# Trunk block with gated mixing, banded, top-k and memory attention

A Trainium2 kernel in Tile, and a series of changes to it. Each change is traced through the code, then its result is given.

The kernel normalizes 1024 rows of `x`, transposes them on the Tensor engine, and keeps them as high and low parts in `hT`, so that `project` can form each product of up to 512 columns from three matmuls per k tile. `wblock` loads a weight block, by default into `"raw"`, and splits it into two tiles, of tag `"w"` for a full 128-column block; accumulators live in the PSUM tags `"pp"`, `"qk"`, `"pt"` and `"pv"`, which share eight banks. Index heads build `score`, a generator searches for the top-k threshold and writes masks, and attention items are woven with that generator by `weave` and `Filler`. Attention values are kept as three bfloat16 parts per head, multiplied by `pv_mm`, summed in `normalized`, gated, and handed to the output projection, in part through `mix_dram`. Tile derives all data ordering from the accesses and hands out the slots of each tag in the order of first writes.

## The inputs

The reference program's inputs, by name, type and shape:

~~~text
x: float32 [1, 1024, 1024]
mem: float32 [1, 256, 1024]
ln_in_g: float32 [1024]
ln_in_b: float32 [1024]
w_in: float32 [1, 1024, 3912]
b_in: float32 [1, 3912]
a_ln_g: float32 [1, 256]
a_ln_b: float32 [1, 256]
a_ws: float32 [1, 4, 128, 128]
a_bs: float32 [1, 4, 128]
b_rel: float32 [1, 4, 257]
t5_table: float32 [32, 4]
w_mem_kv: float32 [1, 1024, 512]
w_out: float32 [1, 1024, 1024]
b_out: float32 [1, 1024]
ln_g: float32 [1, 1024]
ln_b: float32 [1, 1024]
~~~

## The kernel

This version passes the check below. Parts that the changes do not touch are left out, as marked.

~~~python
import math
from contextlib import ExitStack
import numpy as np
import concourse.bass as bass
import concourse.tile as tile
from concourse import mybir
from concourse.masks import make_identity
from concourse._compat import with_exitstack
F32 = mybir.dt.float32
F32R = mybir.dt.float32r
F16 = mybir.dt.float16
BF16 = mybir.dt.bfloat16
U16 = mybir.dt.uint16
F8 = mybir.dt.int8
U32 = mybir.dt.uint32
AF = mybir.ActivationFunctionType
ALU = mybir.AluOpType
AX = mybir.AxisListType
PSUM = bass.MemoryType.PSUM
DRAM = bass.MemoryType.DRAM
P = 128
NB = 8
KT = 8
SEQ = 1024
DM = 1024
EPS = 1e-5
ALPHA = 2.0 ** 0.25
NEG = -1e30
LOW = -2e38
PSHIFT = 14.0 * math.log(2.0)
TOPK = 256
C0_FIRST, LATE = (0, 1, 6, 7, 5), "17 16 15 14 04 13 03 12 02 11 10"
HR = 2
BOOST_Q = 2000
WH = (0, 0)
MHB = 2
LAG_O = 14
OB, LB = 400, 0
LG_AT = 0
PRELOAD = (6,)
FIRST_LOADS = "mmwxgxwxx"
ML_V = (6,)
HR_V = 6
LB_V = (7, 6)
HR_S4 = 3
WO_V = 0
LAG, LAG_T, LAG_S, LAG_C = 22, 15, 4, 6
INDEX_ORDER, EARLY = "h0 q2 h1 q3 h2 h3", "a0 a1 m0 m1"
B0_ORDER, B1_ORDER, C0_PROJ = "g0 v1 g1 k0 k1", "q0 q1 k0 k1 v0 g0 v1 g1", "k0 k1 q0 q1 v0 g0 v1 g1"
RATES = (48, 64, 64, 64)
PRI = 10 ** 6
PACE = ((10,), (8,), (9,), (10,), (15,))
MASKS = (6, 7, 5), (4, 3, 2)
C1_STEPS = 40
C1_ORDER, C1_HELD, HELD_PARTS, HELD_STEPS = "k0 k1 v1 q1 v0 g1", "q0 g0", 5, 16
OUT_FROM, OUT_PER = 3, 1
S4, EV, WB, SB, BOOST = 8, 4, 5, 4, 400
TB = 4
INDEX_GROUPS = (2, 3), (4,), (5,), (6,), (7,)
BANKS = {"pp": 2, "qk": 2, "pt": 3, "pv": 1}
A_U, A_V, A_G, B_Q, B_K, B_V, B_G = 0, 256, 512, 768, 1024, 1280, 1536
C_Q, C_K, C_V, C_G, I_Q, I_K, I_W, M_Q, M_G = 1792, 2048, 2304, 2560, 2816, 3328, 3392, 3400, 3656
def f32(ap):
    return ap.bitcast(F32)
@with_exitstack
def tile_trunk(ctx, tc, x, mem, ln_in_g, ln_in_b, w_in, b_in, a_ln_g, a_ln_b, a_ws, a_bs,
               b_rel_rev, t5_table, w_mem, w_out, b_out, ln_g, ln_b, bucket1h, out):
    nc = tc.nc
    G, SP = nc.gpsimd, nc.sync
    class Engine:
        def __init__(self, engine):
            self.engine, self.after, self.last = engine, None, None
        def __getattr__(self, name):
            op = getattr(self.engine, name)
            def run(*a, **k):
                ins = op(*a, **k)
                self.last = ins.ins
                if self.after is not None:
                    tc.add_manual_dep(ins.ins, self.after.name, mybir.DependencyInfo(
                        mybir.DependencyClass.NoSync, mybir.DependencyReason.DATA), reason="filler")
                return ins
            return run
    PE, V, S = Engine(nc.tensor), Engine(nc.vector), Engine(nc.scalar)
    def run(steps):
        while True:
            try:
                next(steps)
            except StopIteration as e:
                return e.value
    cp = ctx.enter_context(tc.tile_pool(name="cp", bufs=1))
    gp = ctx.enter_context(tc.tile_pool(name="gp", bufs=1))
    ps = ctx.enter_context(tc.tile_pool(name="ps", bufs=1, space=PSUM))
    dp = ctx.enter_context(tc.tile_pool(name="dp", bufs=1, space=DRAM))
    ident = cp.tile([P, P], F32, name="ident")
    make_identity(nc, ident)
    mhalf = cp.tile([P, 1], F32, name="mhalf")
    V.memset(mhalf, -0.5)
    shift1 = cp.tile([P, 1], F32, name="shift1")
    V.memset(shift1, PSHIFT)
    one = cp.tile([P, 1], BF16, name="one")
    S.activation(one, mhalf, AF.Copy, scale=-2.0)
    def bcast(t, vec):
        n = vec.shape[-1]
        SP.dma_start(out=t, in_=bass.AP(tensor=vec.tensor, offset=vec.offset, ap=[[0, P], [1, n]]))
    def rstd_of(var, tmp):
        G.tensor_scalar(tmp, var, EPS, 0.0, ALU.add, ALU.add)
        G.tensor_tensor(tmp, tmp, mhalf, ALU.pow)
    col = {}
    cols = cp.tile([P, KT + 31], F32, name="cols")
    b_col, bias = cols[:, :KT], cols[:, KT:]
    hbias = cp.tile([P, 31], F32, name="hbias")
    spans = ((0, 26, P), (I_K, 1, 72), (M_Q, 4, P))
    for c0, n, _ in spans:
        for t in range(n):
            col[c0 + t * P] = len(col)
    def load_biases():
        rows = ev("rows")[:KT + 31, :P]
        V.memset(rows, 0.0)
        SP.dma_start(out=rows[:KT], in_=ln_in_b.rearrange("(t p) -> t p", p=P))
        for c0, n, m in spans:
            a = KT + col[c0]
            SP.dma_start(out=rows[a:a + n, :m], in_=b_in[c0:c0 + n * m].rearrange("(t p) -> t p", p=m))
        return rows
    def turn_biases(rows):
        pt = bank("pv", "bT")
        n = KT + 31
        PE.transpose(pt[:, :n], rows, ident[:n, :n])
        V.tensor_copy(cols, pt[:, :n])
        V.tensor_scalar(hbias, bias, 0.5, None, ALU.mult)
    h_dram = [dp.tile([P, DM], F32, name=f"h_dram{r}") for r in range(NB)]
    gate_dram = [[dp.tile([P, 512], F32, name=f"gate{k}_{i}") for i in range(2)] for k in range(KT)]
    mix_dram = [dp.tile([P, KT, P], F32, name=f"mix{r}") for r in range(NB)]
    rows_dram = {g: dp.tile([4, 384], F32, name=f"rows_dram{g}") for g in "BC"}
    near_dram = {g: dp.tile([P, 4, 384], F32, name=f"near_dram{g}") for g in "BC"}
    hT = [[gp.tile([P, KT, 512], F32R, tag="big", bufs=4, name=f"hT{part}{i}") for part in "hl"] for i in range(2)]
    def hh(k, a, b):
        return hT[a // 512][0][:, k, a % 512:a % 512 + b - a]
    def hl(k, a, b):
        return hT[a // 512][1][:, k, a % 512:a % 512 + b - a]
    def s4(name, dt=F32R, shape=(P, SEQ)):
        return gp.tile(list(shape), dt, tag="s4", bufs=S4, name=name)
    def small(shape, name, bufs=3):
        return gp.tile(list(shape), F32, tag=name, bufs=bufs, name=name)
    def lane(base):
        was = tc.cur_priority
        tc.cur_priority = base
        return was
    ep = ctx.enter_context(ExitStack())
    E = ep.enter_context(tc.tile_pool(name="ep", bufs=1))
    def ev(name, bufs=EV):
        return E.tile([P, 512], F32, tag="ev", bufs=bufs, name=name)
    def bank(tag, name=None):
        return ps.tile([P, 512], F32, tag=tag, bufs=BANKS[tag], name=name or tag)
    loads = []
    def wblock(w, c0, m=P, places=None):
        src = w[:, c0:c0 + m].rearrange("(k p) c -> p k c", p=P)
        if places:
            raws = [gp.tile([P, 4, P], F32, tag=tag, bufs=bufs, name="raw") for tag, bufs in places]
            for q in range(2):
                loads.append(SP.dma_start(out=raws[q], in_=src[:, 4 * q:4 * q + 4]).ins)
        else:
            raw = E.tile([P, KT, P], F32, tag="raw", bufs=2, name="raw")
            loads.append(SP.dma_start(out=raw[:, :, :m], in_=src).ins)
            raws = [raw[:, 4 * q:4 * q + 4, :m] for q in range(2)]
        ts = []
        if m < P:
            narrow = [gp.tile([P, 2, KT // 2, m], F32R, tag=tag, bufs=1, name="wnar") for tag in ("planes", "score6")]
        for q in range(2):
            t = E.tile([P, 2, 4, P], F32R, tag="w", bufs=WB, name="wblk") if m == P else narrow[q]
            r = raws[q]
            if WH[0] <= len(loads) < WH[1]:
                G.tensor_scalar(t[:, 0], r, 1.0, 0.0, ALU.mult, ALU.add)
            else:
                S.activation(t[:, 0], r, AF.Copy)
            (V if len(loads) < 3 else G).tensor_sub(t[:, 1], r, f32(t[:, 0]))
            ts.append(t)
        return ts
    def project(t, a, b, m=P, hi=hh, lo=hl, tag="pp"):
        acc = bank(tag, "acc")
        for k in range(KT):
            wh, wl = t[k // 4][:, 0, k % 4, :m], t[k // 4][:, 1, k % 4, :m]
            PE.matmul(acc[:m, :b - a], wh, hi(k, a, b), start=(k == 0), stop=False)
            PE.matmul(acc[:m, :b - a], wh, lo(k, a, b), start=False, stop=False)
            PE.matmul(acc[:m, :b - a], wl, hi(k, a, b), start=False, stop=(k == KT - 1))
            yield
        return acc
    HALVES = ((0, 512), (512, 1024))
    def silu_of(acc, bcol):
        hb = hbias[:, bcol:bcol + 1]
        xh, t = ev("xh"), ev("t")
        S.activation(xh, acc, AF.Identity, bias=hb, scale=0.5)
        S.activation(t, acc, AF.Tanh, bias=hb, scale=0.5)
        V.scalar_tensor_tensor(t, t, 1.0, xh, ALU.add, ALU.mult)
        return t
    def gelu_of(acc, bcol):
        xh, t = ev("xh"), ev("t")
        S.activation(xh, acc, AF.Identity, bias=hbias[:, bcol:bcol + 1], scale=0.5)
        S.activation(t, xh, AF.Square)
        G.tensor_scalar(t, t, 4 * 0.044715, 1.0, ALU.mult, ALU.add)
        G.tensor_mul(t, t, xh)
        S.activation(t, t, AF.Tanh, scale=2.0 * math.sqrt(2.0 / math.pi))
        V.scalar_tensor_tensor(t, t, 1.0, xh, ALU.add, ALU.mult)
        return t
    def v_parts(vT, dst, nblk, tag="pp"):
        pt = bank(tag, "vt")
        for j in range(nblk):
            PE.transpose(pt[:, j * P:(j + 1) * P], vT[:, j * P:(j + 1) * P], ident)
        src = pt[:, :nblk * P].rearrange("p (r h d) -> p r h d", r=nblk, h=2)
        res = ev("vr")
        rest = res[:, :nblk * P].rearrange("p (r h d) -> p r h d", r=nblk, h=2)
        S.activation(dst[:, :, :, 0, :], src, AF.Copy)
        V.tensor_sub(rest, src, dst[:, :, :, 0, :])
        S.activation(dst[:, :, :, 1, :], rest, AF.Copy)
        G.tensor_sub(dst[:, :, :, 2, :], rest, dst[:, :, :, 1, :])
    def two_heads(q, k, pieces):
        last = None
        for accs, c, n, qs, ks in pieces:
            for t, (x, y) in enumerate(((q[0], k[0]), (q[1], k[0]), (q[0], k[1]))):
                for odd in range(2):
                    rows = slice(64 * odd, 64 * odd + 64)
                    ins = PE.matmul(accs[odd][:, c:c + n], x[rows, qs:qs + P], y[rows, ks:ks + n],
                                    start=(t == 0), stop=(t == 2))
                    if last is not None:
                        tc.add_manual_dep(ins.ins, last.name, mybir.DependencyInfo(
                            mybir.DependencyClass.NoSync, mybir.DependencyReason.DATA), reason="in turn")
                    last = ins.ins
    def two_banks():
        return bank("qk"), bank("pt", "qk")
    def pieces_of(n):
        return {640: ((0, 384), (384, 640)), 768: ((0, 384), (384, 768)), 896: ((0, 384), (384, 896)),
                1024: ((0, 512), (512, 1024))}.get(n, ((0, n),))
    g_in = s4("g_in", F32)
    mT = [s4(f"mT{i}", F32R, (P, 4, 256)) for i in range(4)]
    def x_load(rb):
        tag = ("S", "S", "S", "S", "s4", "score7", "v3", "v3")[rb]
        xt = gp.tile([P, DM], F32, tag=tag, bufs={"S": SB, "v3": 2, "s4": S4}.get(tag, 1), name="xt")
        SP.dma_start(out=xt, in_=x[rb * P:(rb + 1) * P, :])
        return xt
    def x_rows(rb, xt):
        st = E.tile([P, 2, 6], F32, tag="st", bufs=2, name="st")
        V.bn_stats(st[:, 0], xt[:, :512])
        V.bn_stats(st[:, 1], xt[:, 512:])
        mv = E.tile([P, 2], F32, tag="mv", bufs=2, name="mv")
        V.bn_aggr(mv, st)
        rs = E.tile([P, 1], F32, tag="rs", bufs=2, name="rs")
        with tc.high_priority(offset=BOOST):
            rstd_of(mv[:, 1:2], rs)
        V.scalar_tensor_tensor(xt, xt, mv[:, 0:1], g_in, ALU.subtract, ALU.mult)
        with tc.high_priority(offset=BOOST):
            S.activation(xt, xt, AF.Copy, scale=rs)
    def x_parts(half, xts):
        high, rest = hT[half]
        for k in range(KT):
            pt = bank(("pt", "qk")[k % 2], "xT")
            for j in range(4):
                PE.transpose(pt[:, j * P:(j + 1) * P], xts[j][:, k * P:(k + 1) * P], ident)
            begin = S.activation(high[:, k, :], pt, AF.Identity, bias=b_col[:, k:k + 1])
            end = V.scalar_tensor_tensor(rest[:, k, :], pt, b_col[:, k:k + 1], f32(high[:, k, :]), ALU.add, ALU.subtract)
        return end.ins, begin.ins
    def mem_load(r):
        mt = s4("mt", F32)
        SP.dma_start(out=mt, in_=mem[r * P:(r + 1) * P, :])
        return mt
    def mem_parts(r, mt):
        for q in range(2):
            pt = bank("pt")
            for j in range(4):
                k = 4 * q + j
                PE.transpose(pt[:, j * P:(j + 1) * P], mt[:, k * P:(k + 1) * P], ident)
            src, dst = pt.rearrange("p (a b) -> p a b", a=4), slice(r * P, (r + 1) * P)
            S.activation(mT[q][:, :, dst], src, AF.Copy)
            V.tensor_sub(mT[2 + q][:, :, dst], src, f32(mT[q][:, :, dst]))
    def mhi(k, a, b):
        return mT[k // 4][:, k % 4, a:b]
    def mlo(k, a, b):
        return mT[2 + k // 4][:, k % 4, a:b]
    def gate_half(t, c0, kt, i, tag="pp"):
        acc = yield from project(t, *HALVES[i], tag=tag)
        with tc.high_priority(offset=BOOST):
            g = silu_of(acc, col[c0])
        SP.dma_start(out=gate_dram[kt][i], in_=g)
    def parts_half(t, c0, parts, a, b, boost=BOOST, tag="pp"):
        hi, lo = parts
        acc = yield from project(t, a, b, tag=tag)
        n, bc = b - a, bias[:, col[c0]:col[c0] + 1]
        with tc.high_priority(offset=boost):
            S.activation(hi[:, a:b], acc[:, :n], AF.Identity, bias=bc)
            V.scalar_tensor_tensor(lo[:, a:b], acc[:, :n], bc, f32(hi[:, a:b]), ALU.add, ALU.subtract)
    farB = cp.tile([P, 384], BF16, name="farB")
    V.memset(farB, 0.0)
    V.memset(farB[64:128, 0:64], NEG)
    xts, mts, w_kv = [], [], []
    for what in FIRST_LOADS:
        if what == "x":
            xts.append(x_load(len(xts)))
        if what == "m":
            mts.append(mem_load(len(mts)))
        if what == "w":
            w_kv.append(wblock(w_mem, len(w_kv) * P))
        if what == "g":
            bcast(g_in, ln_in_g)
    rows = load_biases()
    for r in range(2):
        mem_parts(r, mts[r])
    turn_biases(rows)
    for rb in range(4):
        x_rows(rb, xts[rb])
    def kv_of_mem(i):
        t = ev("kv")
        for pair in range(2):
            acc = run(project(w_kv[2 * i + pair], 0, 256, P, mhi, mlo))
            S.activation(t[:, pair * 256:pair * 256 + 256], acc[:, :256], AF.Copy)
        return t
    for pair in range(2):
        w_kv.append(wblock(w_mem, 256 + pair * P, places=((("jk", 1), ("vt", 1)), (("near", 2), ("near", 2)))[pair]))
    xts += [x_load(rb) for rb in range(4, NB)]
    km = kv_of_mem(0)
    first_half = x_parts(0, xts)
    vm = kv_of_mem(1)
    wik = wblock(w_in, I_K, 72)
    wmg = wblock(w_in, M_G)
    ikh = s4("ikh")
    ikl = s4("ikl")
    iwT = s4("iwT", F32)
    def ik_half(a, b):
        acc = run(project(wik, a, b, 72))
        bk = col[I_K]
        with tc.high_priority(offset=BOOST):
            for lo in (0, 64):
                S.activation(ikh[lo:lo + 64, a:b], acc[0:64, :], AF.Identity, bias=bias[0:64, bk:bk + 1])
            S.activation(iwT[64:72, a:b], acc[64:72, :], AF.Identity, bias=bias[64:72, bk:bk + 1])
            for lo in (0, 64):
                V.scalar_tensor_tensor(ikl[lo:lo + 64, a:b], acc[0:64, :], bias[0:64, bk:bk + 1],
                                       f32(ikh[0:64, a:b]), ALU.add, ALU.subtract)
    ik_half(0, 512)
    for rb in range(4, NB):
        with tc.issue_after(first_half[0]) if rb > 5 else ExitStack():
            x_rows(rb, xts[rb])
    run(gate_half(wmg, M_G, 6, 0, "pv"))
    second_half = x_parts(1, xts[4:])
    v3m_t = s4("v3m", BF16, (P, 2048))
    v3m = [v3m_t[:, 768 * i:768 * i + 768].rearrange("p (r h t d) -> p r h t d", r=2, h=2, t=3) for i in range(2)]
    for pair in range(2):
        v_parts(vm[:, pair * 256:pair * 256 + 256], v3m[pair], 2)
    ik_half(512, 1024)
    run(gate_half(wmg, M_G, 6, 1, "pv"))
    iw = cp.tile([P, NB, 8], F32, name="iw")
    km_t = s4("km", F32R, (P, 2, 2, 256))
    kmem = [(km_t[:, 0, i, :], km_t[:, 1, i, :]) for i in range(2)]
    with tc.issue_after(second_half[0]), tc.issue_after(second_half[1]):
        S.activation(km_t[:, 0], km.rearrange("p (i n) -> p i n", i=2), AF.Copy)
        V.tensor_sub(km_t[:, 1], km.rearrange("p (i n) -> p i n", i=2), f32(km_t[:, 0]))
    def near_table(g, t):
        SP.dma_start(out=rows_dram[g], in_=t)
        SP.dma_start(out=near_dram[g], in_=rows_dram[g].unsqueeze(0).to_broadcast([P, 4, 384]))
    def table_loads():
        rev, oh = ev("rev")[:4, :257], ev("oh")[:32, :384]
        tab = E.tile([32, 4], F32, name="tab")
        SP.dma_start(out=rev, in_=b_rel_rev)
        SP.dma_start(out=oh, in_=bucket1h)
        SP.dma_start(out=tab, in_=t5_table)
        return rev, oh, tab
    def tables(rev, oh, tab):
        nbt = ev("nbt")[:4, :384]
        V.memset(nbt, 0.0)
        V.tensor_scalar(nbt[:, 127:383], rev[:, 0:256], rev[:, 0:1], 8.0, ALU.subtract, ALU.mult)
        near_table("B", nbt)
        ptc = bank("pv", "oh")
        PE.matmul(ptc[:4, :384], tab, oh, start=True, stop=True)
        nct = ev("nct")[:4, :384]
        V.tensor_copy(nct, ptc[:4, :384])
        near_table("C", nct)
    RBS = list(range(2, NB))
    score = {rb: gp.tile([P, (rb + 1) * P], F32, name=f"score{rb}", tag=f"score{rb}") for rb in RBS}
    def iq_tile(j):
        t = wblock(w_in, I_Q + j * P)
        q = [s4("iqh"), s4("iql")]
        for a, b in ((256, 512), (512, 1024)):
            run(parts_half(t, I_Q + j * P, q, a, b, BOOST_Q, "pv" if b > 512 and j > 1 else "pp"))
        return q
    def index_heads(j, q):
        for rbs in INDEX_GROUPS:
            rs = {rb: [gp.tile([P, 1024], F32, tag="S", bufs=SB, name="relu") for _ in range(2)] for rb in rbs}
            pieces = [(rb, a, b, two_banks()) for rb in rbs for a, b in pieces_of((rb + 1) * P)]
            two_heads(q, (ikh, ikl), [(accs, 0, b - a, rb * P, a) for rb, a, b, accs in pieces])
            for rb, a, b, accs in pieces:
                for odd in range(2):
                    S.activation(rs[rb][odd][:, a:b], accs[odd][:, :b - a], AF.Relu, scale=0.125)
            for rb in rbs:
                n = (rb + 1) * P
                for odd in range(2):
                    h = 2 * j + odd
                    r = rs[rb][odd]
                    if h == 0:
                        V.tensor_scalar(score[rb], r[:, :n], iw[:, rb, h:h + 1], None, ALU.mult)
                    else:
                        V.scalar_tensor_tensor(score[rb], r[:, :n], iw[:, rb, h:h + 1], score[rb], ALU.mult, ALU.add)
    def gelu_half(t, c0, i):
        acc = yield from project(t, *HALVES[i])
        with tc.high_priority(offset=BOOST):
            return gelu_of(acc, col[c0])
    def gate_of_a(p):
        wu, wg = wblock(w_in, A_U + p * P), wblock(w_in, A_G + p * P)
        for i in range(2):
            u = yield from gelu_half(wu, A_U + p * P, i)
            acc = yield from project(wg, *HALVES[i], tag="pv")
            with tc.high_priority(offset=BOOST):
                g = silu_of(acc, col[A_G + p * P])
                G.tensor_mul(u, u, g)
            SP.dma_start(out=gate_dram[p][i], in_=u)
# ... lines 411 to 422 left out
    def gates_of(order):
        for what, j in order.split():
            if what == "a":
                yield from gate_of_a(int(j))
            if what == "m":
                wg7.append(wg7[0] if wg7 else wblock(w_in, M_G + P))
                yield from gate_half(wg7[0], M_G + P, 7, int(j))
    for what, j in INDEX_ORDER.split():
# ... lines 431 to 435 left out
        run(gates_of(f"{what}{j}"))
        if what == "h" and j == 3:
            for rb in RBS:
                V.memset(score[rb][0:64, (rb + 1) * P - 64:(rb + 1) * P], LOW)
    def spread(pt, n):
        t = gp.tile([P, 10, P], F16, tag="pT", bufs=TB, name="pT")
        ph, pl = [t[:, a:a + 4].rearrange("p j q -> p (j q)") for a in (0, 4)]
        S.activation(ph[:, :n], pt[:, :n], AF.Copy)
        V.tensor_sub(pl[:, :n], pt[:, :n], ph[:, :n])
        return [ph[:, j * P:(j + 1) * P] for j in range(n // P)], [pl[:, j * P:(j + 1) * P] for j in range(n // P)]
    def turned(sc, n):
        row, nb = sc.bitcast(F16), n // P
        both = 4 * n <= 2048
        high, rest = row[:, 2 * n:3 * n], row[:, 3 * n:4 * n] if both else row[:, :n]
        G.tensor_scalar(high, sc[:, :n], 1.0, 0.0, ALU.mult, ALU.add)
        G.tensor_sub(rest, sc[:, :n], high)
        t = gp.tile([P, 10, P], F16, tag="pT", bufs=TB, name="pT")
        if both:
            SP.dma_start_transpose(out=t[:, :2 * nb, :], in_=row[:, 2 * n:4 * n])
        else:
            SP.dma_start_transpose(out=t[:, :nb, :], in_=high)
            SP.dma_start_transpose(out=t[:, nb:2 * nb, :], in_=rest)
        return [t[:, j] for j in range(nb)], [t[:, nb + j] for j in range(nb)]
    def pv_mm(pv, j, ph, pl, v3, first, last):
        PE.matmul(pv[:, j * 192:j * 192 + 192], ph, v3.rearrange("p t d -> p (t d)"),
                  start=first, stop=False)
        PE.matmul(pv[:, j * 192:j * 192 + 128], pl, v3[:, 0:2].rearrange("p t d -> p (t d)"),
                  start=False, stop=last)
    done = []
    def normalized(pv, rsum, kt):
        ri = small([P, 2], "ri")
        V.reciprocal(ri, rsum)
        o = small([P, 2, 64], "o", 2)
        done.append(V.tensor_reduce(o, pv[:, :384].rearrange("p (h t d) -> p h d t", h=2, t=3), AX.X, ALU.add).ins)
        for odd in range(2):
            S.activation(o[:, odd], o[:, odd], AF.Copy, scale=ri[:, odd:odd + 1])
        return o
    def gated(o, gate, dst):
        pt = bank("pt")
        PE.transpose(pt[:, :P], o.rearrange("p h d -> p (h d)"), ident)
        V.tensor_mul(dst, pt[:, :P], gate)
    def gate_of(kt, rb):
        t = gp.tile([P, P], F32, tag="gate", bufs=2, name="gate")
        SP.dma_start(out=t, in_=gate_dram[kt][rb // 4][:, (rb % 4) * P:(rb % 4 + 1) * P])
        return t
    def store_mix(kt, rb, t):
        SP.dma_start(out=mix_dram[rb][:, kt, :], in_=t)
    class Item:
        def __init__(self, scores, turn, values, close=None):
            self.scores, self.turn, self.values, self.close = scores, turn, values, close
    def parts_of(items):
        n = len(items)
        parts = []
        for t in range(n + 3):
            now, prev, prev2, prev3 = [items[t - d] if 0 <= t - d < n else None for d in range(4)]
            if now:
                parts.append(now.scores)
            if prev2:
                parts.append(prev2.values[-1])
            if prev:
                parts.append(prev.turn[0])
            if prev3 and prev3.close:
                parts.append(prev3.close)
            if prev:
                for turn, values in zip(prev.turn[1:], prev.values):
                    parts += [turn, values]
        return parts
    def parts_behind(items, d):
        n = len(items)
# ... lines 505 to 518 left out
        def __init__(self, steps, engines, lag, priority=None):
            self.steps, self.engines, self.lag, self.owed, self.left = steps, engines, lag, 0.0, True
            self.priority = priority
# ... lines 522 to 535 left out
        def finish(self):
            while self.left:
                self.take(1)
    def mark():
        marks.append({e: e.last for e in (PE, V, S)})
    def weave(parts, steps=None, n=0, pacing=(), lag=LAG):
        fillers = [(Filler(steps, (PE,), lag), n)] if steps else []
        for part in parts:
            part()
            mark()
            for f, n in (*fillers, *pacing):
                f.take(n / len(parts))
        for f, _ in fillers:
            f.finish()
    def mix_of_m(pair, rbs, q):
        d = {}
        def scores():
# ... lines 553 to 558 left out
            for r in range(2):
                d["rsum", r] = small([P, 2], "rsum", 5)
                sc = gp.tile([P, 1024], F32, tag="S", bufs=SB, name="sc")
# ... lines 562 to 565 left out
        def values(r):
            ph, pl = d["p", r]
            pv = bank(("pv", "pt")[r], "pv")
            for odd in range(2):
                for i in range(2):
                    pv_mm(pv, odd, ph[2 * odd + i], pl[2 * odd + i], v3m[pair][:, i, odd], i == 0, i == 1)
            d["o", r] = normalized(pv, d["rsum", r], 6)
        def close():
            for r, rb in enumerate(rbs):
                t = small([P, P], "mix", 2)
                gated(d["o", r], gate_of(6 + pair, rb), t)
                store_mix(6 + pair, rb, t)
        return Item(scores, [], [lambda: values(0), lambda: values(1)], close)
    def mix_of(kt, rb, kb0, st, near, far_of, last):
# ... lines 580 to 586 left out
        def scores():
            d["rsum"] = small([P, 2], "rsum", 5)
            d["sc"] = [gp.tile([P, 1024], F32, tag="S", bufs=SB, name="sc") for _ in range(2)]
# ... lines 590 to 612 left out
        def turn(odd, c):
            sc = d["sc"][odd]
            m = min(4, nk - c)
            pt = bank("pt")
            for j in range(m):
                PE.transpose(pt[:, j * P:(j + 1) * P], sc[:, (c + j) * P:(c + j + 1) * P], ident)
            d["p", odd, c] = spread(pt, m * P)
        def values(odd, c):
            if not odd and not c:
                d["pv"] = bank(("pv", "pt")[rb % 2 and by_dma], "pv")
            ph, pl = [part[c:] for part in d["p", odd]] if by_dma else d["p", odd, c]
            for j in range(min(4, nk - c)):
                pv_mm(d["pv"], odd, ph[j], pl[j], v3[:, kb0 + c + j, odd], c + j == 0, c + j == nk - 1)
            if odd and c == chunks[-1]:
                d["o"] = normalized(d["pv"], d["rsum"], kt)
        def close():
            last(lambda dst: gated(d["o"], gate_of(kt, rb), dst))
        steps = [(odd, c) for odd in range(2) for c in chunks]
        return [Item(scores, [] if by_dma else [lambda s=s: turn(*s) for s in steps], [lambda s=s: values(*s) for s in steps], close)]
    def queries_of_m(pair, q):
        wmq = wblock(w_in, M_Q + pair * P)
        q += [s4("mqh"), s4("mql")]
        for a, b in HALVES:
            yield from parts_half(wmq, M_Q + pair * P, q, a, b)
    def attention_of_m(pair, q):
        return parts_behind([mix_of_m(pair, (rb, rb + 1), q) for rb in range(0, NB, 2)], 1)
    atab = s4("atab", F32)
# ... lines 640 to 655 left out
    def a_norm(nat, vt):
        st = E.tile([P, 6], F32, tag="st", bufs=2, name="st")
        V.bn_stats(st, nat)
        mv = E.tile([P, 2], F32, tag="mv", bufs=2, name="mv")
        V.bn_aggr(mv, st)
        rs = E.tile([P, 1], F32, tag="rs", bufs=2, name="rs")
        rstd_of(mv[:, 1:2], rs)
        V.scalar_tensor_tensor(vt, nat, mv[:, 0:1], alg, ALU.subtract, ALU.mult)
        V.scalar_tensor_tensor(vt, vt, rs, alb, ALU.mult, ALU.add)
    def a_rows(ga):
        nat = s4("nat", F32)
        for r2 in range(2):
            pt = bank("pt", "avt")
            for r in range(2):
                for p in range(2):
                    c = (2 * r2 + r) * P
                    PE.transpose(pt[:, r * 256 + p * P:r * 256 + p * P + P], ga[p][:, c:c + P], ident)
            S.activation(nat[:, r2 * 512:r2 * 512 + 512], pt, AF.Copy)
        return nat
    gates_a = {}
    def a_norms(nat, r2):
        vts = gp.tile([P, 2, 256], F32, tag="vt", bufs=1, name="vt")
        for r in range(2):
            a_norm(nat[:, (2 * r2 + r) * 256:(2 * r2 + r + 1) * 256], vts[:, r])
        return vts
    def a_mix(vts, i, r2):
        if i not in gates_a:
            gates_a[i] = [gp.tile([P, 512], F32, tag="near", bufs=2, name="gate_a") for _ in range(2)]
# ... lines 684 to 697 left out
    def near_bias(g, pair):
        t = gp.tile([P, 2, 256], F32, tag="near", bufs=2, name=f"near{g}")
        d = near_dram[g]
        SP.dma_start(out=t, in_=bass.AP(tensor=d.tensor, offset=d.offset + 768 * pair + P - 1,
                                        ap=[[4 * 384 - 1, P], [384, 2], [1, 256]]))
        G.memset(t[0:64, :, 192:256], NEG)
        return t
    class Pair:
        def __init__(self, cq, ck, cv, cg, kt, pair, bank="pt"):
            self.c = [c + pair * P for c in (cq, ck, cv, cg)]
            self.kt, self.bank = kt + pair, bank
            self.w, self.turned = {}, []
        def weight(self, what):
            if what not in self.w:
                self.w[what] = wblock(w_in, self.c["qkvg".index(what)])
            return self.w[what]
        def piece(self, what, half):
# ... lines 715 to 726 left out
            if what == "v":
                if not hasattr(self, "v3"):
                    self.v3 = gp.tile([P, NB, 2, 3, 64], BF16, tag="v3", bufs=2, name="v3")
# ... lines 730 to 734 left out
        def turn(self):
            while self.turned:
                vT, half = self.turned.pop()
                v_parts(vT, self.v3[:, 4 * half:4 * half + 4], 4, self.bank)
        def all(self, order="q0 q1 v0 g0 v1 g1 k0 k1"):
            order = order.split()
            for i, (what, half) in enumerate(order):
                steps = self.piece(what, int(half))
                yield next(steps)
                if order[i + 1:] and order[i + 1][0] == "g":
                    self.weight("g")
                yield from steps
            self.turn()
        def stacks(self):
            return self.q, self.k, self.v3
    B = [Pair(B_Q, B_K, B_V, B_G, 2, p) for p in range(2)]
    C = [Pair(C_Q, C_K, C_V, C_G, 4, p, ("pt", "pp")[p]) for p in range(2)]
    mq = [[], []]
    ga = {}
    def gating_of_a(i, p):
        if not p:
            ga[i] = [None, None, [wblock(w_in, A_V), wblock(w_in, A_V + P)]]
        ga[i][p] = yield from gelu_half(ga[i][2][p], A_V + p * P, i)
# ... lines 758 to 769 left out
    def some(steps, n):
        for _ in range(n):
            yield next(steps)
# ... lines 773 to 791 left out
    def junk():
        return gp.tile([P, 1024], BF16, tag="jk", bufs=1, name="jk")
    NR = len(RBS)
    NV = 3
    cnt = cp.tile([P, NR], F32, name="cnt")
    sgn = cp.tile([P, NR], F32, name="sgn")
    need = cp.tile([P, NR], F32, name="need")
    nn = cp.tile([P, NR], F32, name="nn")
    n511 = cp.tile([P, NR], F32, name="n511")
    nkey = cp.tile([P, NR], F32, name="nkey")
# ... lines 802 to 806 left out
    def search():
        thr = cp.tile([P, NR], U32, name="thr")
        cand = cp.tile([P, NR], U32, name="cand")
        bit = cp.tile([P, NR], U32, name="bit")
        c = cp.tile([P, NR], F32, name="c")
        v, s = slice(0, NV), slice(NV, NR)
        hi = cp.tile([P, NV], U32, name="hi")
        lo = cp.tile([P, NV], F32, name="lo")
        plane, low = [], []
        c0 = 0
        for i in range(NV):
            n = (RBS[i] + 1) * P
            plane.append(planes[:, c0:c0 + n])
            c0 += n
            V.tensor_copy(plane[-1], score[RBS[i]].bitcast(BF16).rearrange("p (n t) -> p n t", t=2)[:, :, 1])
            low.append(score[RBS[i]].bitcast(U16).rearrange("p (n t) -> p n t", t=2)[:, :, 0])
        V.memset(thr, 0)
        V.tensor_scalar(thr[:, s], thr[:, s], 1 << 31, None, ALU.bitwise_or)
        def counts_s():
            for i in range(NV, NR):
                n = (RBS[i] + 1) * P
                S.activation(E.tile([P, 1024], F8, tag="jka", bufs=1, name="jka")[:, :n], score[RBS[i]], AF.Sign,
                             bias=f32(cand[:, i:i + 1]), accum_out=c[:, i:i + 1])
        def settle(b):
            V.tensor_tensor(bit, c, bar, ALU.is_ge)
            V.scalar_tensor_tensor(thr, bit, b, thr, ALU.logical_shift_left, ALU.bitwise_or)
# ... lines 833 to 843 left out
        for i, y in enumerate(plane):
            n = y.shape[-1]
            V.tensor_scalar(junk()[:, :n], y, f32(hi[:, i:i + 1]), None, ALU.is_gt, ALU.add, accum_out=c[:, i:i + 1])
            yield
            same = junk().bitcast(U16)[:, :n]
            V.tensor_scalar(same, y.bitcast(U16), lo[:, i:i + 1], None, ALU.is_equal)
            V.tensor_tensor(y.bitcast(U16), same, low[i], ALU.mult)
            yield
        V.tensor_sub(bar[:, v], bar[:, v], c[:, v])
# ... lines 853 to 863 left out
        t, u, d = f32(thr[:, s]), f32(cand[:, s]), c[:, s]
        V.tensor_scalar(t, t, -1.0, None, ALU.mult)
        V.tensor_scalar(d, t, 2.0 ** -126, None, ALU.is_ge)
        V.tensor_mul(t, t, d)
        V.scalar_tensor_tensor(u, t, 1.25 * 2.0 ** -24, t, ALU.mult, ALU.add)
        for i in range(NV, NR):
            n = (RBS[i] + 1) * P
# ... lines 871 to 877 left out
    planes = gp.tile([P, max(2048, sum((rb + 1) * P for rb in RBS[:NV]))], BF16, tag="planes", bufs=1, name="planes")
# ... lines 879 to 885 left out
    bar = cp.tile([P, NR], F32, name="bar")
# ... lines 887 to 890 left out
    vth = cp.tile([P, NR], F32, name="vth")
    left = cp.tile([P, NR], F32, name="left")
# ... lines 893 to 911 left out
    def search_and_masks():
        yield from search()
        yield from masks(MASKS[0])
    topk = [Filler(search_and_masks(), (V, S), LAG_S, PRI)]
    def pace(i):
        return [(f, n) for f, n in zip(topk, PACE[i])]
    def early_steps():
        yield from gates_of(EARLY)
        yield from queries_of_m(0, mq[0])
# ... lines 921 to 926 left out
    nearB = [near_bias("B", pair) for pair in range(2)]
    def mixes_of_b(pair):
        items = []
        for rb in range(NB):
            kb0 = max(0, rb - 4)
            nfar = max(0, (rb + 1 - kb0) * P - 256)
            def last(write, rb=rb):
                t = small([P, P], "mix", 2)
                write(t)
                store_mix(2 + pair, rb, t)
# ... lines 937 to 944 left out
    def mixes_of_c(pair, rb, last):
        n = (rb + 1) * P
        def near(odd):
            if rb < 2:
                return nearC[pair][:, odd, :]
            t = gp.tile([P, 256], F32, tag="comb", bufs=2, name="comb")
            G.tensor_add(t, score[rb][:, n - 256:n], nearC[pair][:, odd, :])
            return t
        return mix_of(4 + pair, rb, 0, C[pair].stacks(), near, lambda lo, hi: score[rb][:, lo:hi], last)
    stored, opened = set(), {}
    def mixes_of_c0(rb):
        def last(write):
            if rb in opened:
                opened[rb](4, write)
            else:
                t = small([P, P], "mix", 2)
                write(t)
                store_mix(4, rb, t)
            stored.add(rb)
        return mixes_of_c(0, rb, last)
# ... lines 965 to 968 left out
    L = None
    def mixes_of_c1(rb):
        d = {}
        def convert(a, b, src, eng):
            mh, ml = d["m"]
            S.activation(mh[:, a:b, :], src, AF.Copy)
            eng.tensor_sub(ml(a, b), src, f32(mh[:, a:b, :]))
        def load():
            opened[rb] = column
            if L:
                mh = L.tile([P, KT, P], F32R, tag="mh", bufs=MHB, name="mh")
                low = L.tile([P, KT, P], F32R, tag="ml", bufs=MHB, name="ml")
                raw = L.tile([P, KT, P], F32, tag="mixt", bufs=2, name="mixt")
                lows, raws = [[t[:, 0:4, :], t[:, 4:8, :]] for t in (low, raw)]
            else:
                mh = gp.tile([P, KT, P], F32R, tag="planes", bufs=1, name="mh")
                lows = [gp.tile([P, 4, P], F32R, tag=tag, bufs=1, name="ml") for tag in ("jk", "vt")]
                raws = [ev("mixt").rearrange("p (k c) -> p k c", k=4) for _ in range(2)]
            def ml(a, b):
                return lows[a // 4][:, a % 4:a % 4 + b - a, :]
# ... lines 989 to 995 left out
        def column(k, write):
            t = small([P, P], "mix", 2)
            write(t)
            with tc.high_priority(offset=OB):
                convert(k, k + 1, t.unsqueeze(1), V)
        def last(write):
            column(5, write)
            closed.add(rb)
        items = mixes_of_c(1, rb, last)
        first = items[0].scores
        def start():
            if rb not in opened and (L or not opened):
                load()
            first()
# ... lines 1010 to 1013 left out
    def hr_load(rb):
        hr = L.tile([P, DM], F32, tag="hr", bufs=HR, name="hr") if rb > HR_S4 else s4("hr", F32)
        SP.dma_start(out=hr, in_=h_dram[rb])
        return hr
    def project_out(rb, mh, ml):
# ... lines 1019 to 1027 left out
        st = L.tile([P, 4, 6], F32, tag="st", bufs=2, name="st")
        accs = []
        def step(i, k):
            c = slice(i * width, (i + 1) * width)
            acc = accs[c.start // 512][:, c.start % 512:c.start % 512 + width]
            wh, wl = [t[:, k % 4, c] for t in wo[k // 4]]
            PE.matmul(acc, mh[:, k, :], wh, start=(k == 0), stop=False)
            PE.matmul(acc, mh[:, k, :], wl, start=False, stop=False)
            PE.matmul(acc, ml(k, k + 1)[:, 0, :], wh, start=False, stop=(k == 5))
            if k == 5:
                with tc.high_priority(offset=OB):
                    V.tensor_add(hr[:, c], acc, hr[:, c])
                V.bn_stats(st[:, i], hr[:, c])
# ... lines 1041 to 1049 left out
        mv = L.tile([P, 2], F32, tag="mv", bufs=2, name="mv")
        V.bn_aggr(mv, st[:, :pieces])
        rs = L.tile([P, 1], F32, tag="rs", bufs=2, name="rs")
# ... lines 1053 to 1070 left out
    def out_filler():
        while True:
            if ready:
                yield from project_out(*ready.pop(0))
            yield None
# ... lines 1076 to 1079 left out
    wo = [[gp.tile([P, 4, DM], F32R, tag="big", bufs=4, name=f"wo{part}{i}") for part in "hl"] for i in range(2)]
    for k in range(KT):
        hi, lo = [t[:, k % 4, :] for t in wo[k // 4]]
        raw = E.tile([P, DM], F32, tag="raw", bufs=2, name="rawo")
# ... lines 1084 to 1092 left out
    L = ctx.enter_context(tc.tile_pool(name="lp", bufs=1, reuse_waits="tile"))
# ... lines 1094 to 1096 left out
    bo = L.tile([P, DM], F32, name="bo")
    bcast(bo, b_out)
    shift = L.tile([P, DM], F32, tag="hr", bufs=HR, name="shift")
# ... lines 1100 to 1105 left out
    for i, part in enumerate(rest):
        part()
        if i == LG_AT:
            lg = gp.tile([P, DM], F32, tag="planes", bufs=1, name="lg")
            bcast(lg, ln_g)
            lbs = [gp.tile([P, 512], F32, tag=tag, bufs=1, name="lb") for tag in ("jk", "vt")]
# ... lines 1112 to 1118 left out
_SHAPES = ["x", "mem", "ln_in_g", "ln_in_b", "w_in", "b_in", "a_ln_g", "a_ln_b", "a_ws", "a_bs",
           "b_rel_rev", "t5_table", "w_mem_kv", "w_out", "b_out", "ln_g", "ln_b", "bucket1h"]
def _bucket_one_hot():
    m = np.zeros((32, 384), np.float32)
    for t in range(383):
        rel = t - 255
        n = abs(rel)
        b = n if n < 8 else 7 + sum(n >= e for e in (8, 12, 16, 23, 32, 46, 64, 91))
        m[b + (16 if rel > 0 else 0), t] += 8.0
        m[15, t] -= 8.0
    return m
def kernel(**inputs):
# ... lines 1131 to 1137 left out
    for name in _SHAPES:
# ... lines 1139 to 1143 left out
        args.append(nc.dram_tensor("in_" + name, v.shape, mybir.dt.from_np(v.dtype), kind="ExternalInput").ap())
    o = nc.dram_tensor("out", (SEQ, DM), F32, kind="ExternalOutput").ap()
# ... lines 1146 to 1150 left out
~~~

## The check

Each version is built for the chip and then run in the instruction-level simulator with its race detector on. The run must end, and the outputs must be finite and agree with the reference within bounds. A version can fail by a data race (a PSUM bank conflict among them), a semaphore race, a deadlock, NaN or inf, wrong values, a read of memory that it has not written, or a refusal by the build. The simulator fills memory that was never written with NaN and refuses most reads of bytes that still belong to an earlier tile. Tile gives a tile its slot at its first write; tiles of one tag take their slots in the order in which the code first writes them, while other ready work may be reordered; a deadlock over slots is found when the kernel is built.

## Change 1, to the kernel above

~~~diff
--- before.py
+++ after.py
@@ -38,7 +38,7 @@
 OB, LB = 400, 0
 LG_AT = 0
 PRELOAD = (6,)
-FIRST_LOADS = "mmwxgxwxx"
+FIRST_LOADS = "xgmxmwxwx"
 ML_V = (6,)
 HR_V = 6
 LB_V = (7, 6)
@@ -106,27 +106,18 @@
         G.tensor_scalar(tmp, var, EPS, 0.0, ALU.add, ALU.add)
         G.tensor_tensor(tmp, tmp, mhalf, ALU.pow)
     col = {}
-    cols = cp.tile([P, KT + 31], F32, name="cols")
-    b_col, bias = cols[:, :KT], cols[:, KT:]
+    bias = cp.tile([P, 31], F32, name="bias")
     hbias = cp.tile([P, 31], F32, name="hbias")
     spans = ((0, 26, P), (I_K, 1, 72), (M_Q, 4, P))
     for c0, n, _ in spans:
         for t in range(n):
             col[c0 + t * P] = len(col)
     def load_biases():
-        rows = ev("rows")[:KT + 31, :P]
-        V.memset(rows, 0.0)
-        SP.dma_start(out=rows[:KT], in_=ln_in_b.rearrange("(t p) -> t p", p=P))
+        V.memset(hbias, 0.0)
         for c0, n, m in spans:
-            a = KT + col[c0]
-            SP.dma_start(out=rows[a:a + n, :m], in_=b_in[c0:c0 + n * m].rearrange("(t p) -> t p", p=m))
-        return rows
-    def turn_biases(rows):
-        pt = bank("pv", "bT")
-        n = KT + 31
-        PE.transpose(pt[:, :n], rows, ident[:n, :n])
-        V.tensor_copy(cols, pt[:, :n])
-        V.tensor_scalar(hbias, bias, 0.5, None, ALU.mult)
+            a = col[c0]
+            SP.dma_start(out=bias[:m, a:a + n], in_=b_in[c0:c0 + n * m].rearrange("(t p) -> p t", p=m))
+            V.tensor_scalar(hbias[:m, a:a + n], bias[:m, a:a + n], 0.5, None, ALU.mult)
     h_dram = [dp.tile([P, DM], F32, name=f"h_dram{r}") for r in range(NB)]
     gate_dram = [[dp.tile([P, 512], F32, name=f"gate{k}_{i}") for i in range(2)] for k in range(KT)]
     mix_dram = [dp.tile([P, KT, P], F32, name=f"mix{r}") for r in range(NB)]
@@ -152,27 +143,20 @@
     def bank(tag, name=None):
         return ps.tile([P, 512], F32, tag=tag, bufs=BANKS[tag], name=name or tag)
     loads = []
-    def wblock(w, c0, m=P, places=None):
-        src = w[:, c0:c0 + m].rearrange("(k p) c -> p k c", p=P)
-        if places:
-            raws = [gp.tile([P, 4, P], F32, tag=tag, bufs=bufs, name="raw") for tag, bufs in places]
-            for q in range(2):
-                loads.append(SP.dma_start(out=raws[q], in_=src[:, 4 * q:4 * q + 4]).ins)
-        else:
-            raw = E.tile([P, KT, P], F32, tag="raw", bufs=2, name="raw")
-            loads.append(SP.dma_start(out=raw[:, :, :m], in_=src).ins)
-            raws = [raw[:, 4 * q:4 * q + 4, :m] for q in range(2)]
+    def wblock(w, c0, m=P):
+        raw = E.tile([P, KT, P], F32, tag="raw", bufs=2, name="raw")
+        loads.append(SP.dma_start(out=raw[:, :, :m], in_=w[:, c0:c0 + m].rearrange("(k p) c -> p k c", p=P)).ins)
         ts = []
         if m < P:
             narrow = [gp.tile([P, 2, KT // 2, m], F32R, tag=tag, bufs=1, name="wnar") for tag in ("planes", "score6")]
         for q in range(2):
             t = E.tile([P, 2, 4, P], F32R, tag="w", bufs=WB, name="wblk") if m == P else narrow[q]
-            r = raws[q]
+            r = raw[:, 4 * q:4 * q + 4, :m]
             if WH[0] <= len(loads) < WH[1]:
                 G.tensor_scalar(t[:, 0], r, 1.0, 0.0, ALU.mult, ALU.add)
             else:
                 S.activation(t[:, 0], r, AF.Copy)
-            (V if len(loads) < 3 else G).tensor_sub(t[:, 1], r, f32(t[:, 0]))
+            G.tensor_sub(t[:, 1], r, f32(t[:, 0]))
             ts.append(t)
         return ts
     def project(t, a, b, m=P, hi=hh, lo=hl, tag="pp"):
@@ -230,6 +214,7 @@
         return {640: ((0, 384), (384, 640)), 768: ((0, 384), (384, 768)), 896: ((0, 384), (384, 896)),
                 1024: ((0, 512), (512, 1024))}.get(n, ((0, n),))
     g_in = s4("g_in", F32)
+    b_col = cp.tile([P, KT], F32, name="b_col")
     mT = [s4(f"mT{i}", F32R, (P, 4, 256)) for i in range(4)]
     def x_load(rb):
         tag = ("S", "S", "S", "S", "s4", "score7", "v3", "v3")[rb]
@@ -299,10 +284,10 @@
             w_kv.append(wblock(w_mem, len(w_kv) * P))
         if what == "g":
             bcast(g_in, ln_in_g)
-    rows = load_biases()
+    SP.dma_start(out=b_col, in_=ln_in_b.rearrange("(t p) -> p t", p=P))
+    load_biases()
     for r in range(2):
         mem_parts(r, mts[r])
-    turn_biases(rows)
     for rb in range(4):
         x_rows(rb, xts[rb])
     def kv_of_mem(i):
@@ -310,10 +295,9 @@
         for pair in range(2):
             acc = run(project(w_kv[2 * i + pair], 0, 256, P, mhi, mlo))
             S.activation(t[:, pair * 256:pair * 256 + 256], acc[:, :256], AF.Copy)
+            if not i:
+                w_kv.append(wblock(w_mem, 256 + pair * P))
         return t
-    for pair in range(2):
-        w_kv.append(wblock(w_mem, 256 + pair * P, places=((("jk", 1), ("vt", 1)), (("near", 2), ("near", 2)))[pair]))
-    xts += [x_load(rb) for rb in range(4, NB)]
     km = kv_of_mem(0)
     first_half = x_parts(0, xts)
     vm = kv_of_mem(1)
@@ -332,9 +316,11 @@
             for lo in (0, 64):
                 V.scalar_tensor_tensor(ikl[lo:lo + 64, a:b], acc[0:64, :], bias[0:64, bk:bk + 1],
                                        f32(ikh[0:64, a:b]), ALU.add, ALU.subtract)
+    with tc.issue_after(loads[3]):
+        xts += [x_load(rb) for rb in range(4, NB)]
     ik_half(0, 512)
-    for rb in range(4, NB):
-        with tc.issue_after(first_half[0]) if rb > 5 else ExitStack():
+    with tc.issue_after(first_half[0]):
+        for rb in range(4, NB):
             x_rows(rb, xts[rb])
     run(gate_half(wmg, M_G, 6, 0, "pv"))
     second_half = x_parts(1, xts[4:])
~~~

The change reorders the first loads, loads `b_col` and `bias` by DMAs with a transposed access pattern instead of a PE transpose, creates the later `w_mem` blocks inside `kv_of_mem`, and issues the later `x` loads after `loads[3]`. Two things are to be checked: whether the blocks made in `kv_of_mem` get `"raw"` and `"w"` slots without waiting on later work, and whether every element read from `bias` and `hbias` is written.

`FIRST_LOADS = "xgmxmwxwx"` makes two blocks, which take both `"raw"` slots and four of the `WB` = 5 `"w"` slots. In `kv_of_mem(0)` each new `wblock` call stands after the `project` of one of them. Block 2 reuses a `raw` once block 0's two tiles are converted; its tiles are the fifth and sixth, and the sixth needs one tile that `project(w_kv[0], ...)` has read. Block 3 needs two more, and by then both projections are written. Besides their weights they read only `mT`, filled by `mem_parts` above, so every wait points back. `loads[3]` is block 3's load, already traced when the `x` loads name it.

`spans` gives 26 + 1 + 4 = 31 columns. Thirty are loaded over all 128 rows; column `col[I_K]` over 72, and `ik_half` reads only `bias[0:64, ...]` and `bias[64:72, ...]` of it. `hbias` is zeroed whole, then halved from exactly the loaded rows. The pattern `"(t p) -> p t"` puts element t·m + p at row p. The largest such load has 3,328 elements, far below the 65,535 descriptors per engine stated in the Trainium skill's "DMA: Bandwidth & Descriptors".

Verdict: it passes the check.

Result: the version passed the check.

## Change 2, on top of change 1

~~~diff
--- before.py
+++ after.py
@@ -264,9 +264,9 @@
         with tc.high_priority(offset=BOOST):
             g = silu_of(acc, col[c0])
         SP.dma_start(out=gate_dram[kt][i], in_=g)
-    def parts_half(t, c0, parts, a, b, boost=BOOST, tag="pp"):
+    def parts_half(t, c0, parts, a, b, boost=BOOST):
         hi, lo = parts
-        acc = yield from project(t, a, b, tag=tag)
+        acc = yield from project(t, a, b)
         n, bc = b - a, bias[:, col[c0]:col[c0] + 1]
         with tc.high_priority(offset=boost):
             S.activation(hi[:, a:b], acc[:, :n], AF.Identity, bias=bc)
@@ -362,7 +362,7 @@
         t = wblock(w_in, I_Q + j * P)
         q = [s4("iqh"), s4("iql")]
         for a, b in ((256, 512), (512, 1024)):
-            run(parts_half(t, I_Q + j * P, q, a, b, BOOST_Q, "pv" if b > 512 and j > 1 else "pp"))
+            run(parts_half(t, I_Q + j * P, q, a, b, BOOST_Q))
         return q
     def index_heads(j, q):
         for rbs in INDEX_GROUPS:
@@ -830,7 +830,6 @@
         for i, y in enumerate(plane):
             n = y.shape[-1]
             V.tensor_scalar(junk()[:, :n], y, f32(hi[:, i:i + 1]), None, ALU.is_gt, ALU.add, accum_out=c[:, i:i + 1])
-            yield
             same = junk().bitcast(U16)[:, :n]
             V.tensor_scalar(same, y.bitcast(U16), lo[:, i:i + 1], None, ALU.is_equal)
             V.tensor_tensor(y.bitcast(U16), same, low[i], ALU.mult)
~~~

The change removes the `tag` argument of `parts_half`, so both halves of every `iq_tile` accumulate in `"pp"`, and removes one `yield` in `search`. Two things are to be checked: whether the `"pp"` banks are released in order for all the `iq_tile` halves, and whether the steps of `search`, now fewer under the same `PACE`, stay anchored only behind work that does not depend on them.

The old condition `b > 512 and j > 1` sent only the second halves of tiles 2 and 3 to `"pv"`, so all four halves of these tiles now pass through the two `"pp"` banks. A bank is freed once `parts_half` has written `hi` and `lo`, the `s4` tiles `iqh` and `iql`. `ikh`, `ikl`, `v3m_t`, `km_t` and two query pairs make eight `s4` tiles, so a third pair takes over slots of the first. `INDEX_ORDER` puts `h0` before `q2` and `h1` before `q3`, and `index_heads` uses `"qk"`, `"pt"` and `"S"`, never `"pp"`. The pair it reads is thus released without any `"pp"` bank, and the banks drain in order.

`NV` = 3, so `search` has three steps fewer, and under an unchanged `PACE` each later step is traced no later than it was. `Engine` adds its edge to `self.after.name`, an instruction that must already exist, so anchors lie earlier in the trace and cannot read what a later step writes. Within the merged step the first `junk()` tile has one accessor, the `is_gt` count, after which the single `"jk"` slot is free for `same`. The masks still follow all of `search` and, traced no later than before, still precede the reads in `mixes_of_c`.

Verdict: it passes the check.

Result: the version passed the check.

## Change 3, to the kernel above

~~~diff
--- before.py
+++ after.py
@@ -376,7 +376,7 @@
         t = wblock(w_in, I_Q + j * P)
         q = [s4("iqh"), s4("iql")]
         for a, b in ((256, 512), (512, 1024)):
-            run(parts_half(t, I_Q + j * P, q, a, b, BOOST_Q, "pv" if b > 512 and j > 1 else "pp"))
+            run(parts_half(t, I_Q + j * P, q, a, b))
         return q
     def index_heads(j, q):
         for rbs in INDEX_GROUPS:
@@ -844,7 +844,6 @@
         for i, y in enumerate(plane):
             n = y.shape[-1]
             V.tensor_scalar(junk()[:, :n], y, f32(hi[:, i:i + 1]), None, ALU.is_gt, ALU.add, accum_out=c[:, i:i + 1])
-            yield
             same = junk().bitcast(U16)[:, :n]
             V.tensor_scalar(same, y.bitcast(U16), lo[:, i:i + 1], None, ALU.is_equal)
             V.tensor_tensor(y.bitcast(U16), same, low[i], ALU.mult)
~~~

The change makes `iq_tile` call `parts_half` with its default boost and `"pp"` bank for both halves, and removes the `yield` after the `is_gt` count in `search`. Two things are to be checked: whether the `"pp"` banks can be evacuated in order at the ordinary boost, and whether the steps of `search`, now fewer under the same `PACE`, are anchored only behind work that does not depend on them.

With the defaults of `parts_half`, both halves of each `iq_tile` use `"pp"`, which has two banks, and the boost is `BOOST` = 400 instead of 2000. A boost ranks ready work only; it adds no edge, and slots of one tag still go out in code order. A bank becomes free after the `S.activation` into `hi` and the `V.scalar_tensor_tensor` into `lo`. For tiles 2 and 3 these need `s4` slots that earlier query pairs hold. `INDEX_ORDER` places `h0` ahead of `q2` and `h1` ahead of `q3`, and `index_heads` accumulates in `two_banks()`, that is `"qk"` and `"pt"`. It ends without a `"pp"` bank, so the evacuation never waits on a later holder of its own tag.

The loop over `plane` runs `NV` = 3 times, so three steps disappear. `PACE` is the same, hence every following step enters the trace at the same part or earlier. `run` in `Engine` needs `self.after.name` when it adds the edge, so an anchor is always an instruction traced before the step, which cannot read what the step writes. The two `junk()` tiles now share one step: the first is only written by the `is_gt` count, and its `"jk"` slot then passes to `same`. `search_and_masks` still yields all of `search` before the masks overwrite `score`.

Verdict: it passes the check.

Result: the version passed the check.
